# A change to a kernel

A Trainium2 kernel in Tile for eight cores. Each change is traced through the code before it is run; then its result is given, and at the end why.

## The inputs

From the reference program:

~~~python
D_MODEL = 1024
BATCH = 1
SEQ = 1024
DEPTH = 1
NSA_HEADS = 8
NSA_KV_GROUPS = 2
NSA_GROUP = NSA_HEADS // NSA_KV_GROUPS
NSA_HEAD_DIM = 64
ROPE_DIM = NSA_HEAD_DIM // 4
ROPE_THETA = 500000.0
CMP_BLOCK = 32
CMP_STRIDE = 16
CMP_HIDDEN = 256
SLC_BLOCK = 64
SLC_TOPK = 16
WINDOW = 512
Q_BLOCK = 128
RET_HEADS = 4
RET_QK_DIM = 128
RET_V_DIM = 256
RET_CHUNK = 128
RET_ROPE_THETA = 10000.0
D_FF = 2816
CONV_WIDTH = 3
EPS = 1e-6
NEG = -1e30
NSA_Q_W = NSA_HEADS * NSA_HEAD_DIM
NSA_KV_W = NSA_KV_GROUPS * NSA_HEAD_DIM
RET_QK_W = RET_HEADS * RET_QK_DIM
RET_V_W = RET_HEADS * RET_V_DIM
IN_SPLITS = (NSA_Q_W, 6 * NSA_KV_W, 3 * NSA_HEADS, RET_QK_W, RET_QK_W, RET_V_W, RET_V_W, 2 * D_MODEL)
IN_PROJ_W = sum(IN_SPLITS)
kernel_name = 'hybrid_nsa_retention_convffn'
_drawn_inputs = setup_float32
def setup_float32(seed: int = 0) -> dict:
    key = jax.random.key(0)
    ks = jax.random.split(key, 20)
    f32 = jnp.float32
    L = DEPTH
    def nrm(k, shape, fan_in):
        return jax.random.normal(k, shape, f32) * (fan_in ** -0.5)
    def gain(k, shape):
        return 1.0 + 0.02 * jax.random.normal(k, shape, f32)
    return {
        'x': jax.random.normal(ks[0], (BATCH, SEQ, D_MODEL), f32),
        'norm_mix_w': gain(ks[1], (L, D_MODEL)),
        'w_in': nrm(ks[2], (L, D_MODEL, IN_PROJ_W), D_MODEL),
        'cmp_pe_k': 0.02 * jax.random.normal(ks[3], (L, CMP_BLOCK, NSA_HEAD_DIM), f32),
        'cmp_w1_k': nrm(ks[4], (L, CMP_BLOCK * NSA_HEAD_DIM, CMP_HIDDEN), CMP_BLOCK * NSA_HEAD_DIM),
        'cmp_w2_k': nrm(ks[5], (L, CMP_HIDDEN, NSA_HEAD_DIM), CMP_HIDDEN),
        'cmp_pe_v': 0.02 * jax.random.normal(ks[6], (L, CMP_BLOCK, NSA_HEAD_DIM), f32),
        'cmp_w1_v': nrm(ks[7], (L, CMP_BLOCK * NSA_HEAD_DIM, CMP_HIDDEN), CMP_BLOCK * NSA_HEAD_DIM),
        'cmp_w2_v': nrm(ks[8], (L, CMP_HIDDEN, NSA_HEAD_DIM), CMP_HIDDEN),
        'w_nsa_branch': nrm(ks[9], (L, NSA_Q_W, D_MODEL), NSA_Q_W),
        'ret_gn_w': gain(ks[10], (L, RET_HEADS, RET_V_DIM)),
        'w_ret_branch': nrm(ks[11], (L, RET_V_W, D_MODEL), RET_V_W),
        'w_mix_out': nrm(ks[12], (L, D_MODEL, D_MODEL), D_MODEL),
        'norm_ffn_w': gain(ks[13], (L, D_MODEL)),
        'w_ffn_up': nrm(ks[14], (L, D_MODEL, 2 * D_FF), D_MODEL),
        'ffn_conv_w': nrm(ks[15], (L, CONV_WIDTH, 2 * D_FF), CONV_WIDTH),
        'ffn_conv_b': 0.01 * jax.random.normal(ks[16], (L, 2 * D_FF), f32),
        'w_ffn_down': nrm(ks[17], (L, D_FF, D_MODEL), D_FF),
        'norm_final_w': gain(ks[18], (D_MODEL,)),
    }
def setup_float32(seed=0):
    import zlib
    import numpy as np
    out = dict(_drawn_inputs(seed))
    spreads = {}
    factors = {'norm_mix_w': 3.577,
     'cmp_pe_k': 64.0,
     'cmp_pe_v': 64.0,
     'ret_gn_w': 8.0,
     'norm_ffn_w': 11.746,
     'ffn_conv_b': 24.031,
     'norm_final_w': 8.435}
    for name, (base, spread) in spreads.items():
        noise = np.random.default_rng([zlib.crc32(name.encode()), seed]).standard_normal(out[name].shape)
        drawn = base * np.exp(spread * noise) if base else spread * noise
        out[name] = jnp.asarray(drawn.astype(out[name].dtype))
    for name, factor in factors.items():
        out[name] = (out[name] * factor).astype(out[name].dtype)
    return out
def setup_inputs():
    return {k: jnp.asarray(v).astype(jnp.bfloat16) for k, v in setup_float32(0).items()}
~~~

## The kernel

This version passes the check below. Parts that the changes do not touch are left out, as marked.

~~~python
import numpy as np
import ml_dtypes
from contextlib import ExitStack
import concourse.bass as bass
import concourse.tile as tile
from concourse import mybir
from concourse.kernels.custom_comms.operand import get_peer_info
from concourse.libnrt import ArmIdentity
BF = mybir.dt.bfloat16
F32 = mybir.dt.float32
ACT = mybir.ActivationFunctionType
ALU = mybir.AluOpType
AX = mybir.AxisListType
NPBF = ml_dtypes.bfloat16
S = 1024
EPS = 1e-6
NEG = -1e30
FF = 352
GROUPS = [list(range(8))]
def input_shard_spec():
    q = ("core_b", "hbm")
    return {
        "cmp_w1_k": (None, None, q),
        "cmp_w1_v": (None, None, q),
        "cmp_w2_k": (None, q, None),
        "cmp_w2_v": (None, q, None),
    }
def _rope(dim, theta):
    half = dim // 2
    inv = np.power(np.float32(theta), -np.arange(half, dtype=np.float32) / half)
    ang = np.arange(S, dtype=np.float32)[:, None] * inv[None, :].astype(np.float32)
    return np.cos(ang).astype(np.float64), np.sin(ang).astype(np.float64)
# ... lines 33 to 57 left out
        ret[h, 0], ret[h, 1] = cr * qd, sr * qd
        ret[h, 2], ret[h, 3] = cr * kd, sr * kd
    pick = np.zeros((3, 3, S))
    for b in range(3):
        pick[b, b] = 1.0
    valid0 = (p >= 31).astype(np.float32)[:, None]
    return dict(
        ident=ident.astype(NPBF), masks=masks.astype(NPBF), cmp_ct=cmp_bias.T.astype(NPBF).copy(),
        rope_n=rope_n.astype(np.float32).copy(), ret=ret.reshape(8, 2 * 64, S).astype(NPBF),
        valid0=valid0, pick=pick.astype(NPBF),
    )
def _peer(arm, rank):
    want = arm.logical - arm.logical % 8 + rank
    node = arm.node_id_4
    dst = next(a for a in (ArmIdentity(node * 128 + k, n=256) for k in range(128)) if a.logical == want)
    return get_peer_info(arm.pa, dst.pa), get_peer_info(dst.pa, arm.pa)
def kernel(tc, ins, outs):
    nc = tc.nc
    T = {k: nc.inline_tensor(v, name="tab_" + k) for k, v in _tables().items()}
    x = ins["x"][0]
    w_in = ins["w_in"][0].rearrange("(k p) c -> p k c", p=128)
    out = outs[0][0]
    pid = nc.sync.snap(nc.sync.partition_id())
    grp = nc.sync.snap(pid // 4)
    rh = nc.sync.snap(pid // 2)
    rside = nc.sync.snap(pid % 2)
    gp2 = nc.gpsimd.snap((nc.gpsimd.partition_id() // 2) * 2)
    apid = nc.scalar.snap(nc.scalar.partition_id())
    vpid = nc.vector.snap(nc.vector.partition_id())
    vg4 = nc.vector.snap((vpid // 4) * 4)
    mm = nc.tensor.matmul
    V, A, PE = nc.vector, nc.scalar, nc.tensor
    D = nc.sync.dma_start
    DA = nc.scalar.dma_start
    K = tc.keep_in_program_order
    def KD(**k):
        return K(D(**k))
    def KA(**k):
        return K(DA(**k))
    es = ExitStack()
    with es:
        W = es.enter_context(tc.sbuf_pool(name="W", bufs=1))
        psA = es.enter_context(tc.psum_pool(name="psA", bufs=4))
        psB = es.enter_context(tc.psum_pool(name="psB", bufs=1))
        psC = es.enter_context(tc.psum_pool(name="psC", bufs=2))
        psD = es.enter_context(tc.psum_pool(name="psD", bufs=1))
        def bank(shape=(128, 512), dt=F32):
            return psA.tile(list(shape), dt, name="bank", tag="bank")
        def fbank(shape=(128, 512), dt=F32):
            return psB.tile(list(shape), dt, name="fbank", tag="fbank")
        def cbank(shape=(128, 512), dt=F32):
            return psC.tile(list(shape), dt, name="cbank", tag="cbank")
        def dbank(shape=(128, 512), dt=F32):
            return psD.tile(list(shape), dt, name="dbank", tag="dbank")
        streams = iter(range(100))
        def exchange(dst, src, pat, how, ns=3000):
            with tc.collective(replica_groups=GROUPS, shared_outs=[dst], sems=1, stream=next(streams)) as cc:
                (recv,) = cc.sems
                inc = cc.remote_dma_broadcast_einops(dst, src, remote_sem=recv, **{how: pat})
                cc.wait_inc(recv, inc, acquire=[dst], expected_ns=ns)
        def allgather(dst, src, ns=3000):
            exchange(dst, src, "R p f -> S p R f", "repeat", ns)
        def gather(pairs):
            with tc.collective(replica_groups=GROUPS, shared_outs=[d for d, _ in pairs], sems=len(pairs), stream=next(streams)) as cc:
                incs = [cc.remote_dma_broadcast_einops(d, s_, remote_sem=sem, repeat="R p f -> S p R f") for (d, s_), sem in zip(pairs, cc.sems)]
                for (d, _), sem, inc in zip(pairs, cc.sems, incs):
                    cc.wait_inc(sem, inc, acquire=[d], expected_ns=1000)
        def wt(shape, name, dt=BF, pool=None, **k):
            return (pool or W).tile(list(shape), dt, name=name, **k)
# ... lines 127 to 129 left out
        cmp_tc = msk[:, 768:1280].rearrange("p (i c) -> p i c", c=64)
        wret = wt([128, 8, 1024], "wret", tag="wret")
        wnsa = wt([128, 4, 1024], "wnsa")
        wmix = wt([128, 8, 1024], "wmix")
        wup = wt([128, 8, 2, FF], "wup")
        orT = wt([128, 8, 128], "orT")
        hTa = wt([128, 8, 4, 128], "hTa", tag="bigA")
        hTb = wt([128, 8, 4, 128], "hTb", tag="bigB")
        xT = wt([128, 8, 128], "xT")
        ones_bf = wt([128, 128], "ones_bf")
        cvec = wt([8, FF], "cvec")
        nvec = wt([8, 128], "nvec")
        cvT = wt([128, 3, 8], "cvT", F32)
# ... lines 143 to 150 left out
        X = half.enter_context(tc.sbuf_pool(name="X", bufs=3))
        E = early.enter_context(tc.sbuf_pool(name="E", bufs=1))
# ... lines 153 to 169 left out
        cmp_ct = wt([128, S], "cmp_ct", pool=S1)
        def wslice(dst, off, n):
            KD(out=dst, in_=w_in[:, :, bass.ds(off, n)])
        ks = wt([128, 4, 256], "ks", pool=S1)
        kw = wt([128, 4, 256], "kw", pool=S1)
# ... lines 175 to 177 left out
        V.memset(kc[:], 0.0)
        KD(out=xt[:], in_=x[bass.ds(pid * 128, 128), :])
        DA(out=ident[:], in_=T["ident"][:, :])
        DA(out=wnm[:], in_=ins["norm_mix_w"][0].rearrange("(k p) -> k p", p=128))
        for k in range(0, 8, 4):
            KD(out=wkv[:, k:k + 4], in_=w_in[:, k:k + 4, 512:1280])
        KD(out=tabk[:], in_=T["rope_n"][:, bass.ds(pid, 1), :])
        wslice(wq3[:, :, 0:64], pid * 64, 64)
        wslice(wq3[:, :, 64:192], pid * 128 + 2328, 128)
        with nc.allow_non_contiguous_dma(reason="three gate columns"):
            wslice(wq3[:, :, 192:195], pid * 3 + 1280, 3)
# ... lines 189 to 192 left out
        V.tensor_scalar(out=ssq[:], in0=ssq[:], scalar1=1.0 / 1024, scalar2=EPS, op0=ALU.mult, op1=ALU.add)
        nc.gpsimd.tensor_tensor(out=ssq[:], in0=ssq[:], in1=cneg[:, 0:1], op=ALU.pow)
        tp = cbank((128, 8), BF)
# ... lines 196 to 207 left out
        def hT(k, c):
            return (hTa, hTb)[k // 4][:, c * 4:(c + 1) * 4, k % 4, :]
        def hTt(k, i):
            return (hTa, hTb)[k // 4][:, i, k % 4, :]
# ... lines 212 to 214 left out
        KD(out=gate[0:1, 0:1], in_=hTa[0:1, 7, 0, 0:1])
        wslice(wqr[:], rside * 512 + rh * 128 + 1304, 128)
        KD(out=tabq[:], in_=T["rope_n"][:, :, :])
        KD(out=msk[:], in_=T["masks"][:, :])
        KD(out=ks[64:67], in_=T["pick"][1].rearrange("p (r t) -> p r t", r=4))
        KD(out=kw[64:67], in_=T["pick"][2].rearrange("p (r t) -> p r t", r=4))
        KD(out=kc[64:67, :], in_=T["pick"][0, :, 0:128])
        KD(out=gate[0:1, 2:3], in_=hTb[0:1, 7, 0, 0:1])
        KD(out=pe2[:, 0:64], in_=ins["cmp_pe_k"][0])
        KD(out=pe2[:, 64:128], in_=ins["cmp_pe_v"][0])
# ... lines 225 to 228 left out
        KD(out=tabr[0:64], in_=T["ret"][bass.ds(pid, 1), :, :].rearrange("o (a p) s -> p (o a) s", p=64))
        V.tensor_copy(out=tabr[64:128], in_=tabr[0:64])
        wslice(wgr[:], pid * 128 + 3352, 128)
        wslice(wgm[:], pid * 256 + 4376, 256)
        KD(out=gnwb[:], in_=ins["ret_gn_w"][0].rearrange("h e -> (h e)")[None, bass.ds(pid * 128, 128)].to_broadcast([128, 128]))
        KD(out=cmp_ct[:], in_=T["cmp_ct"][:, :])
        KD(out=valid0[:], in_=T["valid0"][:, :])
        KD(out=cvec[0:6, :], in_=ins["ffn_conv_w"][0].rearrange("j (g c) -> (j g) c", g=2)[:, bass.ds(pid * FF, FF)])
        KD(out=cvec[6:8, :], in_=ins["ffn_conv_b"][0].rearrange("(g c) -> g c", g=2)[:, bass.ds(pid * FF, FF)])
        KD(out=nvec[:], in_=ins["norm_ffn_w"][0].rearrange("(k p) -> k p", p=128))
        def rope16(buf, tab, shape):
            t1 = X.tile(list(shape) + [16], F32, name="rp1", bufs=2)
            t2 = X.tile(list(shape) + [16], F32, name="rp2", bufs=2)
            V.tensor_tensor(out=t1[:], in0=buf[..., 0:16], in1=tab[0], op=ALU.mult)
            V.tensor_tensor(out=t2[..., 0:8], in0=buf[..., 8:16], in1=tab[1], op=ALU.mult)
            V.tensor_tensor(out=t2[..., 8:16], in0=buf[..., 0:8], in1=tab[2], op=ALU.mult)
            V.tensor_tensor(out=buf[..., 0:16], in0=t1[:], in1=t2[:], op=ALU.add)
# ... lines 246 to 253 left out
        V.tensor_copy(out=kvs[:, :, 0, :], in_=p0[:, :, 2, :])
        V.tensor_copy(out=kvs[:, :, 1, :], in_=p1[:, :, 1, :])
# ... lines 256 to 265 left out
        tp = cbank((128, 2, 2, 128), BF)
# ... lines 267 to 269 left out
        V.tensor_copy(out=snd[:, :, 0:2, :], in_=tp[:])
# ... lines 271 to 279 left out
        for kk in range(2):
            for i in range(8):
                for k in range(kk * 4, kk * 4 + 4):
                    mm(pq[i // 2][:, i % 2, 0:195], lhsT=hTt(k, i), rhs=wq3[:, k, 0:195], start=(k == 0 and i % 2 == 0), stop=(k == 7), skip_group_check=True)
        for i in range(0, 8, 2):
            p = pq[i // 2]
# ... lines 286 to 293 left out
        marks = {}
        qk = wt([128, 2, S], "qk", pool=S1)
        qr, kr = qk[:, 0, :], qk[:, 1, :]
        qkm = wt([128, S], "qkm", pool=S1)
        def ret_rope(t1, t2, c):
            cs = slice(c * 512, (c + 1) * 512)
            p2 = bank()
            with tc.issue_after(marks["s1"].ins):
                mm(p2[:], lhsT=swap_r, rhs=t1[:], start=True, stop=False)
                mm(p2[:], lhsT=ident[:], rhs=t2[:], start=False, stop=True)
            A.copy(out=qkm[:, cs], in_=p2[:])
        def ret_proj():
            pend = []
            for c in range(2):
                p = (dbank, cbank)[c]()
                for k in range(8):
                    mm(p[:], lhsT=wqr[:, k, :], rhs=hT(k, c), start=(k == 0), stop=(k == 7))
                    yield
                raw = X.tile([128, 512], BF, name="raw")
                A.copy(out=raw[:], in_=p[:])
                cs = slice(c * 512, (c + 1) * 512)
                t1 = X.tile([128, 512], BF, name="t1")
                t2 = X.tile([128, 512], BF, name="t2")
                V.tensor_tensor(out=t1[:], in0=raw[:], in1=tabr[:, 1, cs], op=ALU.mult)
                V.tensor_tensor(out=t2[:], in0=raw[:], in1=tabr[:, 0, cs], op=ALU.mult)
                pend.append((t1, t2, c))
            for _ in range(10):
                yield
            ret_rope(*pend[0])
            yield
            ret_rope(*pend[1])
            with tc.collective(replica_groups=GROUPS, shared_outs=[qk[:]], sems=1, stream=next(streams)) as cc:
                (recv,) = cc.sems
                for arm in tc.SwitchCoreId([mybir.EngineType.Pool], n=256):
                    rank = arm.logical % 8
                    for r in (rank ^ 1, rank):
                        to, _ = _peer(arm, r)
                        cc.remote_dma(qk[:, rank % 2, :], qkm[:], remote_sem=recv, pid=to.peer_pid, routing_id=to.peer_routing_id, dma_engine_mask=to.peer_dma_mask)
                    total = sum(bin(_peer(arm, r)[1].peer_dma_mask).count("1") for r in (rank ^ 1, rank))
                    cc.wait_inc(recv, total, acquire=[qk[:]], expected_ns=3000)
            while True:
                yield
        cmpT = wt([128, S], "cmpT", pool=S1)
        vsw = wt([128, 8, 2, 65], "vsw", pool=S1)
        vc = wt([128, 65], "vc", pool=S1)
        V.memset(vc[:], 0.0)
        V.memset(vc[:, 64:65], 2.0)
        V.memset(vsw[:, :, :, 64:65], 2.0)
        def pick(a, rows=slice(0, 128)):
            return kvall[rows, :, a, :]
        V.tensor_copy(out=ks[0:64].rearrange("p a (r t) -> p (a r) t", t=128), in_=pick(0, slice(0, 64)))
        V.tensor_copy(out=kw[0:64].rearrange("p a (r t) -> p (a r) t", t=128), in_=pick(0, slice(64, 128)))
        A.copy(out=cmpT[:].rearrange("p (r t) -> p r t", r=8), in_=pick(1))
        A.copy(out=vsw[:, :, :, 0:64], in_=pick(2).rearrange("p r (b d) -> p r b d", b=2))
        ksf = ks[:].rearrange("p r t -> p (r t)")
        kwf = kw[:].rearrange("p r t -> p (r t)")
        rp = ret_proj()
        def step(g, n=1):
            for _ in range(n):
                next(g)
        def loads():
            for k in range(0, 8, 2):
                KA(out=wret[:, k:k + 2], in_=ins["w_ret_branch"][0].rearrange("(k p) c -> p k c", p=128)[:, k:k + 2, :])
                yield
            for k in range(0, 4, 2):
                KA(out=wnsa[:, k:k + 2], in_=ins["w_nsa_branch"][0].rearrange("(k p) c -> p k c", p=128)[:, k:k + 2, :])
                yield
            for k in range(0, 8, 2):
                KA(out=wmix[:, k:k + 2], in_=ins["w_mix_out"][0].rearrange("(k p) c -> p k c", p=128)[:, k:k + 2, :])
                yield
            up_src = ins["w_ffn_up"][0].rearrange("(k p) (g c) -> p k g c", p=128, g=2)
            for k in range(0, 8, 4):
                for g in range(2):
                    KA(out=wup[:, k:k + 4, g], in_=up_src[:, k:k + 4, g, bass.ds(apid * FF, FF)])
                    yield
            while True:
                yield
        ld = loads()
        grs = wt([128, 8, 128], "grs", pool=S1)
        gms = wt([128, 2, 8, 128], "gms", pool=S1)
        gnwh = wt([128, 128], "gnwh", pool=S1)
        V.tensor_scalar(out=gnwh[:], in0=gnwb[:], scalar1=0.5, scalar2=None, op0=ALU.mult)
        def filler():
            for h in range(2):
                p = fbank((128, 4, 128))
                for z in range(4):
                    for k in range(8):
                        mm(p[:, z, :], lhsT=hTt(k, h * 4 + z), rhs=wgr[:, k, :], start=(k == 0), stop=(k == 7))
                        if k % 4 == 3:
                            yield
                th = X.tile([128, 4, 128], BF, name="th", bufs=2)
                A.activation(out=th[:], in_=p[:], func=ACT.Tanh, scale=0.5)
                gc = X.tile([128, 4, 128], BF, name="gc", bufs=2)
                g1 = X.tile([128, 4, 128], BF, name="g1", bufs=2)
                A.copy(out=gc[:], in_=p[:])
                V.scalar_tensor_tensor(out=g1[:], in0=th[:], scalar=1.0, in1=gc[:], op0=ALU.add, op1=ALU.mult)
                V.tensor_tensor(out=grs[:, h * 4:h * 4 + 4, :], in0=g1[:], in1=gnwh[:].rearrange("p (o f) -> p o f", o=1).to_broadcast([128, 4, 128]), op=ALU.mult)
            for g in range(2):
                for c in range(2):
                    p = (fbank, dbank)[c * g]()
                    for k in range(8):
                        mm(p[:], lhsT=wgm[:, k, g * 128:(g + 1) * 128], rhs=hT(k, c), start=(k == 0), stop=(k == 7))
                        yield
                    A.activation(out=gms[:, g, c * 4:c * 4 + 4, :], in_=p[:].rearrange("p (s t) -> p s t", t=128), func=ACT.Tanh, scale=0.5)
            while True:
                yield
        fl_ = [filler()]
        def fill(n=1):
            for _ in range(n):
                next(fl_[0])
        mx = wt([128, 8, 3, 2], "mx", F32, pool=S1)
        nmx = wt([128, 8, 67], "nmx", pool=S1)
# ... lines 406 to 408 left out
        def s1(i):
            q = qz[:, i * 128:(i + 1) * 128]
            jobs = []
            for b, key in ((1, ksf), (2, kwf)):
                blocks = list(range(0 if b == 1 else max(0, i - 4), i + 1))
                for n, a in enumerate(range(0, len(blocks), 4)):
                    bl = blocks[a:a + 4]
                    if b == 2 and len(blocks) == 5:
                        bl = blocks[0:3] if n == 0 else blocks[3:5]
                    def job(bl=bl, b=b, key=key, n=n):
                        p = bank()
                        wdt = 128 * len(bl)
                        masks = [(bi, m_diag) for bi in range(len(bl)) if bl[bi] == i]
                        if b == 2 and i - 4 in bl:
                            masks.append((bl.index(i - 4), m_far))
                        marks["s1"] = mm(p[:, 0:wdt], lhsT=q, rhs=key[:, bl[0] * 128:bl[0] * 128 + wdt], start=True, stop=not masks)
                        for z, (bi, m_) in enumerate(masks):
                            mm(p[:, bi * 128:(bi + 1) * 128], lhsT=ident[:], rhs=m_, start=False, stop=(z == len(masks) - 1))
                        V.reduce_max(out=mx[:, i, b, n:n + 1], in_=p[:, 0:wdt], axis=AX.X)
                    jobs.append(job)
            return jobs
        def s1c(i):
            with tc.high_priority():
                q = qz[:, i * 128:(i + 1) * 128]
                p = cbank((128, 64))
                mm(p[:], lhsT=q, rhs=kc[:, 0:64], start=True, stop=False)
                mm(p[:], lhsT=ident[:], rhs=cmp_tc[:, i, :], start=False, stop=True)
                V.reduce_max(out=mx[:, i, 0, 0:1], in_=p[:], axis=AX.X)
        def put_max(h0):
            with tc.high_priority():
                V.tensor_reduce(out=mx1[:, h0:h0 + 4, :], in_=mx[:, h0:h0 + 4], axis=AX.X, op=ALU.max)
                V.tensor_scalar(out=nmx[:, h0:h0 + 4, 64:67], in0=mx1[:, h0:h0 + 4, :], scalar1=-1.0, scalar2=None, op0=ALU.mult)
                p = cbank((67, 512))
                for z in range(4):
                    marks["max"] = mm(p[:, z * 128:(z + 1) * 128], lhsT=nmx[:, h0 + z, :], rhs=ident[:], start=True, stop=True)
                V.tensor_copy(out=qa[64:67, h0 * 128:h0 * 128 + 512], in_=p[64:67, :])
        def s2(c):
            jobs = []
            for j in range(8):
                for b, key, P in ((1, ksf, Ps), (2, kwf, Pw)):
# ... lines 449 to 452 left out
                    def job(b=b, key=key, P=P, j=j, lo=lo, hi=hi):
                        p = bank()
                        masks = []
                        if lo == j * 128:
                            masks.append((0, m_diagT))
                        if b == 2 and (j + 4) * 128 >= lo and (j + 5) * 128 <= hi:
                            masks.append(((j + 4) * 128 - lo, m_farT))
                        marks["s2"] = mm(p[:, 0:hi - lo], lhsT=key[:, j * 128:(j + 1) * 128], rhs=qa[:, lo:hi], start=True, stop=not masks)
                        for z, (o, m_) in enumerate(masks):
                            mm(p[:, o:o + 128], lhsT=ident[:], rhs=m_, start=False, stop=(z == len(masks) - 1))
                        A.activation(out=P[j][:, lo - j * 128:hi - j * 128], in_=p[:, 0:hi - lo], func=ACT.Exp, scale=0.125)
                    jobs.append(job)
            def jobc():
                p = bank()
                mm(p[:], lhsT=kc[:], rhs=qa[:, c * 512:(c + 1) * 512], start=True, stop=False)
                mm(p[:], lhsT=ident[:], rhs=cmp_ct[:, c * 512:(c + 1) * 512], start=False, stop=True)
                A.activation(out=Pc[:, c * 512:(c + 1) * 512], in_=p[:], func=ACT.Exp, scale=0.125)
            return [jobc] + jobs
# ... lines 471 to 473 left out
        def pv(i):
            p = (cbank if i < 4 else bank)((128, 3, 65))
            for b, P, lo in ((1, Ps, 0), (2, Pw, max(0, i - 4))):
                for j in range(lo, i + 1):
                    with tc.issue_after(marks["s2"].ins):
                        mm(p[:, b, :], lhsT=P[j][:, (i - j) * 128:(i - j + 1) * 128], rhs=vsw[:, j, b - 1, :], start=(j == lo), stop=(j == i))
            with tc.issue_after(marks["s2"].ins):
                mm(p[:, 0, :], lhsT=Pc[:, i * 128:(i + 1) * 128], rhs=vc[:], start=True, stop=True)
            V.reciprocal(out=rec[:, i, :], in_=p[:, :, 64])
            V.scalar_tensor_tensor(out=coef[:, i, :], in0=gt[:, i, :], scalar=1.0, in1=rec[:, i, :], op0=ALU.add, op1=ALU.mult)
            if i == 0:
                V.tensor_tensor(out=coef[:, 0, 0:1], in0=coef[:, 0, 0:1], in1=valid0[:], op=ALU.mult)
            oa = X.tile([128, 64], F32, name="oa")
            if True:
                V.tensor_scalar(out=oa[:], in0=p[:, 0, 0:64], scalar1=coef[:, i, 0:1], scalar2=None, op0=ALU.mult)
            V.scalar_tensor_tensor(out=oa[:], in0=p[:, 1, 0:64], scalar=coef[:, i, 1:2], in1=oa[:], op0=ALU.mult, op1=ALU.add)
            V.scalar_tensor_tensor(out=oas[:, i, :], in0=p[:, 2, 0:64], scalar=coef[:, i, 2:3], in1=oa[:], op0=ALU.mult, op1=ALU.add)
        oret = wt([128, 8, 128], "oret", F32, pool=S1)
        st6 = wt([128, 8, 6], "st6", F32, pool=S1)
# ... lines 493 to 495 left out
        def retention():
            for n in range(9):
                if n < 8:
                    ns = slice(n * 128, (n + 1) * 128)
                    p = bank((128, 128))
                    mm(p[:], lhsT=kr[:, ns], rhs=qr[:, ns], start=True, stop=True)
                    scs[n] = X.tile([128, 128], BF, name="sc")
                    V.tensor_tensor(out=scs[n][:], in0=p[:], in1=causal01, op=ALU.mult)
                    if n < 7:
                        pk = cbank((128, 128), BF)
                        PE.transpose(pk[:], kr[:, ns], ident[:])
                        krts[n] = X.tile([128, 128], BF, name="krt")
                        A.copy(out=krts[n][:], in_=pk[:])
                yield
                if n:
                    m = n - 1
                    ms = slice(m * 128, (m + 1) * 128)
                    po = bank((128, 128))
                    mm(po[:], lhsT=scs[m][:], rhs=vr[:, m, :], start=True, stop=(m == 0))
                    if m < 7:
                        mm(state[:], lhsT=krts[m][:], rhs=vr[:, m, :], start=(m == 0), stop=(m == 6), skip_group_check=True)
                    if m:
                        mm(po[:], lhsT=qr[:, ms], rhs=sbfs[m][:], start=False, stop=True)
                    if m < 7:
                        sbfs[m + 1] = X.tile([128, 128], BF, name="sbf")
                        A.copy(out=sbfs[m + 1][:], in_=state[:])
                    yield
                    V.bn_stats(out=st6[:, m, :], in_=po[:])
                    A.copy(out=oret[:, m, :], in_=po[:])
                    V.bn_aggr(out=stats[:, m, :], in_=st6[:, m, :])
            while True:
                yield
        hb = wt([128, 64], "hb", F32, pool=S1)
        g1 = wt([128, 64], "cg1", F32, pool=S1)
# ... lines 530 to 533 left out
        def compress():
# ... lines 535 to 538 left out
            for l in range(32):
                mm(ph[:, 0:63], lhsT=w1[:, l, :], rhs=cmpT[:, l:l + 62 * 16 + 1:16], start=(l == 0), stop=(l == 31), skip_group_check=True)
            for l in range(32):
                mm(ph[:, 63:64], lhsT=w1[:, l, :], rhs=peT[:, l:l + 1], start=(l == 0), stop=(l == 31), skip_group_check=True)
            V.tensor_copy(out=g1[:], in_=ph[:])
            V.tensor_scalar(out=hb[:], in0=g1[:], scalar1=g1[:, 63:64], scalar2=None, op0=ALU.add)
            V.tensor_tensor(out=g1[:], in0=hb[:], in1=hb[:], op=ALU.mult)
            V.tensor_scalar(out=g1[:], in0=g1[:], scalar1=0.044715, scalar2=1.0, op0=ALU.mult, op1=ALU.add)
            V.tensor_tensor(out=g1[:], in0=g1[:], in1=hb[:], op=ALU.mult)
            A.activation(out=g2[:], in_=g1[:], func=ACT.Tanh, scale=0.7978845608028654)
            V.tensor_scalar(out=hb[:], in0=hb[:], scalar1=0.5, scalar2=None, op0=ALU.mult)
            V.scalar_tensor_tensor(out=hid[:], in0=g2[:], scalar=1.0, in1=hb[:], op0=ALU.add, op1=ALU.mult)
            step(rp, 4)
            pc = cbank((128, 64))
            mm(pc[:], lhsT=w2[:], rhs=hid[:], start=True, stop=True)
            V.tensor_copy(out=csend[:], in_=pc[:])
            allgather(call[:], csend[:], 0)
# ... lines 556 to 563 left out
            for job in s1(i):
                job()
                step(rp, 1 if job is None else 2)
            if i == 2:
                compress()
        stall = wt([128, 8, 16], "stall", F32, pool=S1)
        pw = []
        sth = wt([128, 2, 8], "sth", F32, pool=S1)
        def group_stats():
            V.tensor_scalar(out=sth[:, 0, :], in0=stats[:, :, 0], scalar1=-0.5, scalar2=None, op0=ALU.mult)
            V.tensor_scalar(out=sth[:, 1, :], in0=stats[:, :, 1], scalar1=0.5, scalar2=0.5 * EPS, op0=ALU.mult, op1=ALU.add)
            allgather(stall[:], sth[:].rearrange("p a b -> p (a b)"), 0)
        mean = wt([128, 8], "mean", F32, pool=S1)
        var = wt([128, 8], "var", F32, pool=S1)
        dif = wt([128, 8], "dif", F32, pool=S1)
        st2 = wt([128, 2, 2, 8], "st2", F32, pool=S1)
        def group_norm():
            G = nc.gpsimd
            G.tensor_copy(out=st2[:].rearrange("p r a b -> p r (a b)"), in_=stall[:, bass.ds(gp2, 2), :])
            G.tensor_tensor(out=dif[:], in0=st2[:, 0, 0, :], in1=st2[:, 1, 0, :], op=ALU.subtract)
            G.tensor_tensor(out=dif[:], in0=dif[:], in1=dif[:], op=ALU.mult)
            G.tensor_tensor(out=var[:], in0=st2[:, 0, 1, :], in1=st2[:, 1, 1, :], op=ALU.add)
            G.tensor_tensor(out=var[:], in0=var[:], in1=dif[:], op=ALU.add)
            G.tensor_tensor(out=var[:], in0=var[:], in1=cneg[:], op=ALU.pow)
            G.tensor_tensor(out=mean[:], in0=st2[:, 0, 0, :], in1=st2[:, 1, 0, :], op=ALU.add)
            pw.append(G.tensor_tensor(out=mean[:], in0=mean[:], in1=var[:], op=ALU.mult))
        rt = retention()
        for z, job in enumerate(s1(4) + s1(5)):
            job()
            step(rp, 1)
            if z % 2:
                fill(1)
        step(rp, 8)
        for z, job in enumerate(s1(6) + s1(7)):
            job()
            step(rt, 2)
            fill(1)
            if z % 2:
                next(ld)
        step(rt, 20)
        group_stats()
        early.close()
        L = half.enter_context(tc.sbuf_pool(name="L", bufs=1, reuse_waits="tile"))
        Ps = [wt([128, S - 128 * j], f"Ps{j}", pool=L) for j in range(8)]
        Pw = [wt([128, min(640, S - 128 * j)], f"Pw{j}", pool=L) for j in range(8)]
        Pc = wt([128, S], "Pc", pool=L)
        cs_ = wt([128, 64], "cs_", pool=S1)
        with tc.high_priority():
            with nc.allow_low_precision(reason="bf16 operand of the next matmul"):
                V.tensor_reduce(out=cs_[:], in_=call[:, bass.ds(vg4, 4), :].rearrange("p r c -> p c r"), axis=AX.X, op=ALU.add)
            V.tensor_copy(out=kc[0:64, 0:63], in_=cs_[0:64, 0:63])
            tp = cbank((64, 128), BF)
            PE.transpose(tp[:], cs_[:], ident[:])
            V.tensor_copy(out=vc[0:63, 0:64], in_=tp[0:63, 64:128])
        fill(8)
        for i in range(8):
            s1c(i)
            if i % 3 == 0:
                next(ld)
        fill(2)
        put_max(0)
        fill(4)
        put_max(4)
        fill(2)
        group_norm()
        ors = wt([128, 8, 128], "ors", pool=L)
        orx = wt([128, 8, 128], "orx")
        for z, job in enumerate(s2(0) + s2(1)):
            job()
            if z % 3 == 2:
                fill(1)
            if z % 2 == 0 and z < 16:
                i = z // 2
                on = X.tile([128, 128], BF, name="on")
                V.tensor_scalar(out=on[:], in0=oret[:, i, :], scalar1=var[:, i:i + 1], scalar2=mean[:, i:i + 1], op0=ALU.mult, op1=ALU.add)
                V.tensor_tensor(out=ors[:, i, :], in0=on[:], in1=grs[:, i, :], op=ALU.mult)
            if z == 15:
                exchange(orx[:], ors[:], "R p S f -> S p R f", "rearrange")
            if z >= 11 and z % 2 and z < 19:
                pv((z - 11) // 2)
            if z in (21, 23, 25):
                pv((z - 13) // 2)
            if z < 12:
                next(ld)
        pv(7)
        for _ in range(12):
            next(ld)
        oax = wt([128, 8, 64], "oax")
        exchange(oax[:], oas[:], "R p S f -> S p R f", "rearrange")
        fill(40)
        gm = wt([128, 8, 2, 128], "gm")
        exchange(gm[:], gms[:], "R p g S f -> S p R g f", "rearrange", 1000)
        gmf = gm[:].rearrange("p r g t -> p (r g) t")
        tp = cbank((128, 4, 8), BF)
        for a in range(3):
            n = min(128, FF - a * 128)
            PE.transpose(tp[0:n, a, :], cvec[:, a * 128:a * 128 + n], ident[0:8, 0:8])
        PE.transpose(tp[:, 3, :], nvec[:], ident[0:8, 0:8])
        A.copy(out=cvT[:, 0:2], in_=tp[:, 0:2])
        A.copy(out=cvT[0:96, 2], in_=tp[0:96, 2])
        A.copy(out=wnf[:], in_=tp[:, 3])
        for k in range(8):
            A.activation(out=wup[:, k], in_=wup[:, k], func=ACT.Copy, scale=wnf[:, k:k + 1])
        pas, pbs = [], []
        for z in range(2):
            tp = cbank((128, 4, 128), BF)
            for k in range(4):
                PE.transpose(tp[:, k, :], orx[:, z * 4 + k, :], ident[:])
            V.tensor_copy(out=orT[:, z * 4:z * 4 + 4, :], in_=tp[:])
        for z in range(2):
            pb = bank((128, 4, 128))
            for c in range(4):
                c0 = (z * 4 + c) * 128
                for k in range(8):
                    mm(pb[:, c, :], lhsT=wret[:, k, c0:c0 + 128], rhs=orT[:, k, :], start=(k == 0), stop=(k == 7))
            pbs.append(pb)
        mbs = []
        mbb = wt([128, 4, 4, 128], "mbb", F32, tag="bigB")
        for z in range(2):
            mb = mbb[:, z]
            V.scalar_tensor_tensor(out=mb, in0=gmf[:, 8 + z * 4:12 + z * 4, :], scalar=1.0, in1=pbs[z][:], op0=ALU.add, op1=ALU.mult)
            mbs.append(mb)
        oaT = wt([128, 4, 128], "oaT")
        tp = cbank((128, 4, 128), BF)
        oaf = oax[:].rearrange("p r f -> p (r f)")
        for k in range(4):
            PE.transpose(tp[:, k, :], oaf[:, k * 128:(k + 1) * 128], ident[:])
        V.tensor_copy(out=oaT[:], in_=tp[:])
        for z in range(2):
            pa = bank((128, 4, 128))
            for c in range(4):
                c0 = (z * 4 + c) * 128
                for k in range(4):
                    mm(pa[:, c, :], lhsT=wnsa[:, k, c0:c0 + 128], rhs=oaT[:, k, :], start=(k == 0), stop=(k == 3))
            pas.append(pa)
        half.close()
        S2 = es.enter_context(tc.sbuf_pool(name="S2", bufs=1, reuse_waits="tile"))
        X = es.enter_context(tc.sbuf_pool(name="X2", bufs=3, reuse_waits="tile"))
        wfin = wt([128, 1024], "wfin", pool=S2)
        wdn = [wt([128, 8, 1024], f"wdn{j}", pool=S2) for j in range(3)]
        dn_src = ins["w_ffn_down"][0].rearrange("(r q) c -> q r c", q=FF)
        def load_down(j):
            n = min(128, FF - j * 128)
            for r in range(0, 8, 2):
                KD(out=wdn[j][0:n, r:r + 2, :], in_=dn_src[j * 128:j * 128 + n, r:r + 2, :])
        mT = wt([128, 8, 128], "mT", pool=S2)
        for z in range(2):
            ma = X.tile([128, 4, 128], F32, name="ma", bufs=2)
            V.scalar_tensor_tensor(out=ma[:], in0=gmf[:, z * 4:z * 4 + 4, :], scalar=1.0, in1=pas[z][:], op0=ALU.add, op1=ALU.mult)
            V.tensor_tensor(out=mT[:, z * 4:z * 4 + 4, :], in0=ma[:], in1=mbs[z], op=ALU.add)
        x1 = wt([128, 8, 128], "x1", pool=S2)
        x1all = [wt([128, 8, 4, 128], f"x1all{z}", tag=("bigA", "bigB")[z]) for z in range(2)]
        pss = dbank((128, 128))
        sqs = []
        def add_sq(z):
            for c in range(2):
                k = z * 2 + c
                mm(pss[:], lhsT=ones_bf[:], rhs=sqs[z][:, c, :], start=(k == 0), stop=(k == 7), skip_group_check=True)
        pairs = []
        px = [cbank((128, 4, 128)) for _ in range(2)]
        for c in range(8):
            for k in range(4):
                mm(px[c // 4][:, c % 4, :], lhsT=wmix[:, k, c * 128:(c + 1) * 128], rhs=mT[:, k, :], start=(k == 0 and c % 4 == 0), stop=False, skip_group_check=True)
        for z in range(4):
            p = px[z // 2][:, (z % 2) * 2:(z % 2) * 2 + 2, :]
            for c in range(z * 2, z * 2 + 2):
                for k in range(4, 8):
                    mm(px[c // 4][:, c % 4, :], lhsT=wmix[:, k, c * 128:(c + 1) * 128], rhs=mT[:, k, :], start=False, stop=(k == 7), skip_group_check=True)
            x1q = X.tile([128, 2, 128], BF, name="x1q", bufs=4)
            V.scalar_tensor_tensor(out=x1[:, z * 2:z * 2 + 2, :], in0=p, scalar=0.5, in1=xT[:, z * 2:z * 2 + 2, :], op0=ALU.mult, op1=ALU.add)
            A.activation(out=x1q[:], in_=x1[:, z * 2:z * 2 + 2, :], func=ACT.Square)
            sqs.append(x1q)
            if z:
                add_sq(z - 1)
            pairs.append((x1all[z // 2][:, :, (z % 2) * 2:(z % 2) * 2 + 2, :].rearrange("p r k t -> p r (k t)"), x1[:, z * 2:z * 2 + 2, :].rearrange("p k t -> p (k t)")))
        add_sq(3)
        rs = wt([128, 128], "rs", F32, pool=S2)
        rsall = wt([128, 8, 128], "rsall", F32, pool=S2)
        V.tensor_scalar(out=rs[:], in0=pss[:], scalar1=1.0 / 1024, scalar2=EPS, op0=ALU.mult, op1=ALU.add)
        V.reciprocal(out=rs[:], in_=rs[:])
        A.activation(out=rs[:], in_=rs[:], func=ACT.Sqrt)
        gather(pairs + [(rsall[:], rs[:])])
        KD(out=gate[0:1, 1:2], in_=x1all[1][0:1, 7, 0, 0:1])
        load_down(0)
        load_down(1)
        load_down(2)
        KD(out=wfin[:], in_=ins["norm_final_w"][None, :].to_broadcast([128, 1024]))
        act = [wt([128, 8, 128], f"act{j}", pool=S2) for j in range(3)]
        actx = [wt([128, 8, 128], f"actx{j}", pool=S2) for j in range(3)]
        for j in range(3):
            n = min(128, FF - j * 128)
            cvs = []
            for g in range(2):
                u = X.tile([128, 1026], BF, name="u", bufs=2)
                K(V.memset(u[:, 0:2], 0.0))
                pp = [bank(), bank()]
                for z in range(2):
                    if j == 0:
                        for k in range(z * 4, z * 4 + 4):
                            for c in range(2):
                                mm(pp[c][0:n], lhsT=wup[:, k, g, j * 128:j * 128 + n], rhs=x1all[k // 4][:, c * 4:c * 4 + 4, k % 4, :], start=(k == 0), stop=(k == 7))
                    else:
                        c = z
                        for k in range(8):
                            mm(pp[c][0:n], lhsT=wup[:, k, g, j * 128:j * 128 + n], rhs=x1all[k // 4][:, c * 4:c * 4 + 4, k % 4, :], start=(k == 0), stop=(k == 7))
                for c in range(2):
                    V.tensor_tensor(out=u[0:n, 2 + c * 512:514 + c * 512], in0=pp[c][0:n], in1=rsall[0:n, c * 4:c * 4 + 4, :].rearrange("p r t -> p (r t)"), op=ALU.mult)
                t = X.tile([128, S], F32, name="t", bufs=2)
                A.activation(out=t[0:n], in_=u[0:n, 2:1026], func=ACT.Identity, scale=cvT[0:n, j, 4 + g:5 + g], bias=cvT[0:n, j, 6 + g:7 + g])
                V.scalar_tensor_tensor(out=t[0:n], in0=u[0:n, 1:1025], scalar=cvT[0:n, j, 2 + g:3 + g], in1=t[0:n], op0=ALU.mult, op1=ALU.add)
                V.scalar_tensor_tensor(out=t[0:n], in0=u[0:n, 0:1024], scalar=cvT[0:n, j, g:g + 1], in1=t[0:n], op0=ALU.mult, op1=ALU.add)
                cvs.append(t)
            sg = X.tile([128, S], BF, name="sg", bufs=1)
            A.activation(out=sg[0:n], in_=cvs[0][0:n], func=ACT.Silu)
# ... lines 778 to 780 left out
        for n in range(2):
            for k in range(4):
                mm(po[n][:, k * 128:(k + 1) * 128], lhsT=x1[:, n * 4 + k, :], rhs=ident[:], start=(k == 0), stop=False, skip_group_check=True)
        for j in range(3):
            m = min(128, FF - j * 128)
            for r, n in [(r, n) for r in range(8) for n in range(2)] if j < 2 else [(r, n) for n in range(2) for r in range(8)]:
                    mm(po[n][:], lhsT=actx[j][0:m, r, :], rhs=wdn[j][0:m, r, n * 512:(n + 1) * 512], start=False, stop=(j == 2 and r == 7), skip_group_check=True)
        fs = wt([128, 2], "fs", F32, pool=S2)
        fr = wt([128, 1], "fr", F32, pool=S2)
        fo = wt([128, 1024], "fo", pool=S2)
        fall = wt([128, 8, 1024], "fall", tag="wret")
        for n in range(2):
            junk2 = X.tile([128, 512], BF, name="junk2", bufs=1)
            A.activation(out=junk2[:], in_=po[n][:], func=ACT.Square, accum_out=fs[:, n:n + 1])
        V.tensor_tensor(out=fr[:], in0=fs[:, 0:1], in1=fs[:, 1:2], op=ALU.add)
        V.tensor_scalar(out=fr[:], in0=fr[:], scalar1=1.0 / 1024, scalar2=EPS, op0=ALU.mult, op1=ALU.add)
        nc.gpsimd.tensor_tensor(out=fr[:], in0=fr[:], in1=cneg[:, 0:1], op=ALU.pow)
        for n in range(2):
            V.scalar_tensor_tensor(out=fo[:, n * 512:(n + 1) * 512], in0=po[n][:], scalar=fr[:], in1=wfin[:, n * 512:(n + 1) * 512], op0=ALU.mult, op1=ALU.mult)
        NP = 4
        pc_ = [slice(n * 1024 // NP, (n + 1) * 1024 // NP) for n in range(NP)]
        with tc.collective(replica_groups=GROUPS, shared_outs=[fall[:]], sems=NP, stream=next(streams)) as cc:
            for arm in tc.SwitchCoreId([mybir.EngineType.Pool], n=256):
                rank = arm.logical % 8
                to, _ = _peer(arm, 0)
                for n in range(NP):
                    cc.remote_dma(fall[:, rank, pc_[n]], fo[:, pc_[n]], remote_sem=cc.sems[n], pid=to.peer_pid, routing_id=to.peer_routing_id, dma_engine_mask=to.peer_dma_mask)
                if rank == 0:
                    total = sum(bin(_peer(arm, r)[1].peer_dma_mask).count("1") for r in range(8))
                    for n in range(NP):
                        cc.wait_inc(cc.sems[n], total, acquire=[fall[:, :, pc_[n]]])
        for n in range(NP):
            D(out=out.rearrange("(r p) f -> p r f", p=128)[:, :, pc_[n]], in_=fall[:, :, pc_[n]], cond=(pid == 0))
~~~

## The check

Each version is built for the chip and then run in the instruction-level simulator with its race detector on. The run must end, and the outputs must be finite and agree with the reference within bounds. A version can fail by a data race, a semaphore race, a deadlock, NaN or inf, wrong values, a read of memory that it has not written, or a refusal by the build. The simulator fills memory that was never written with NaN and refuses most reads of bytes that still belong to an earlier tile. Tile gives a tile its slot at its first write; tiles of one tag take their slots in the order in which the code first writes them, while other ready work may be reordered; a deadlock over slots is found when the kernel is built.

## Change 1, to the kernel above

~~~diff
--- before.py
+++ after.py
@@ -82,7 +82,6 @@
     rh = nc.sync.snap(pid // 2)
     rside = nc.sync.snap(pid % 2)
     gp2 = nc.gpsimd.snap((nc.gpsimd.partition_id() // 2) * 2)
-    apid = nc.scalar.snap(nc.scalar.partition_id())
     vpid = nc.vector.snap(nc.vector.partition_id())
     vg4 = nc.vector.snap((vpid // 4) * 4)
     mm = nc.tensor.matmul
@@ -351,24 +350,24 @@
         def step(g, n=1):
             for _ in range(n):
                 next(g)
-        def loads():
-            for k in range(0, 8, 2):
-                KA(out=wret[:, k:k + 2], in_=ins["w_ret_branch"][0].rearrange("(k p) c -> p k c", p=128)[:, k:k + 2, :])
-                yield
-            for k in range(0, 4, 2):
-                KA(out=wnsa[:, k:k + 2], in_=ins["w_nsa_branch"][0].rearrange("(k p) c -> p k c", p=128)[:, k:k + 2, :])
-                yield
-            for k in range(0, 8, 2):
-                KA(out=wmix[:, k:k + 2], in_=ins["w_mix_out"][0].rearrange("(k p) c -> p k c", p=128)[:, k:k + 2, :])
-                yield
+        pace = wt([1, 32], "pace")
+        def later_loads():
+            chunks = []
+            for k in range(8):
+                chunks.append((wret[:, k], ins["w_ret_branch"][0].rearrange("(k p) c -> p k c", p=128)[:, k, :], wret[0:1, k, 0:1]))
+            for k in range(4):
+                chunks.append((wnsa[:, k], ins["w_nsa_branch"][0].rearrange("(k p) c -> p k c", p=128)[:, k, :], wnsa[0:1, k, 0:1]))
+            for k in range(8):
+                chunks.append((wmix[:, k], ins["w_mix_out"][0].rearrange("(k p) c -> p k c", p=128)[:, k, :], wmix[0:1, k, 0:1]))
             up_src = ins["w_ffn_up"][0].rearrange("(k p) (g c) -> p k g c", p=128, g=2)
-            for k in range(0, 8, 4):
-                for g in range(2):
-                    KA(out=wup[:, k:k + 4, g], in_=up_src[:, k:k + 4, g, bass.ds(apid * FF, FF)])
-                    yield
-            while True:
-                yield
-        ld = loads()
+            for k in range(8):
+                chunks.append((wup[:, k], up_src[:, k, :, bass.ds(pid * FF, FF)], wup[0:1, k, 0, 0:1]))
+            KD(out=pace[0:1, 30:31], in_=qk[0:1, 0, 0:1])
+            KD(out=pace[0:1, 31:32], in_=qk[0:1, 1, 0:1])
+            for n, (dst, src, _) in enumerate(chunks):
+                if n > 1:
+                    KD(out=pace[0:1, n:n + 1], in_=chunks[n - 2][2])
+                KD(out=dst, in_=src)
         grs = wt([128, 8, 128], "grs", pool=S1)
         gms = wt([128, 2, 8, 128], "gms", pool=S1)
         gnwh = wt([128, 128], "gnwh", pool=S1)
@@ -594,12 +593,11 @@
             if z % 2:
                 fill(1)
         step(rp, 8)
+        later_loads()
         for z, job in enumerate(s1(6) + s1(7)):
             job()
             step(rt, 2)
             fill(1)
-            if z % 2:
-                next(ld)
         step(rt, 20)
         group_stats()
         early.close()
@@ -618,8 +616,6 @@
         fill(8)
         for i in range(8):
             s1c(i)
-            if i % 3 == 0:
-                next(ld)
         fill(2)
         put_max(0)
         fill(4)
@@ -643,11 +639,7 @@
                 pv((z - 11) // 2)
             if z in (21, 23, 25):
                 pv((z - 13) // 2)
-            if z < 12:
-                next(ld)
         pv(7)
-        for _ in range(12):
-            next(ld)
         oax = wt([128, 8, 64], "oax")
         exchange(oax[:], oas[:], "R p S f -> S p R f", "rearrange")
         fill(40)
@@ -681,14 +673,15 @@
         mbb = wt([128, 4, 4, 128], "mbb", F32, tag="bigB")
         for z in range(2):
             mb = mbb[:, z]
-            V.scalar_tensor_tensor(out=mb, in0=gmf[:, 8 + z * 4:12 + z * 4, :], scalar=1.0, in1=pbs[z][:], op0=ALU.add, op1=ALU.mult)
+            last = V.scalar_tensor_tensor(out=mb, in0=gmf[:, 8 + z * 4:12 + z * 4, :], scalar=1.0, in1=pbs[z][:], op0=ALU.add, op1=ALU.mult)
             mbs.append(mb)
         oaT = wt([128, 4, 128], "oaT")
         tp = cbank((128, 4, 128), BF)
         oaf = oax[:].rearrange("p r f -> p (r f)")
         for k in range(4):
             PE.transpose(tp[:, k, :], oaf[:, k * 128:(k + 1) * 128], ident[:])
-        V.tensor_copy(out=oaT[:], in_=tp[:])
+        with tc.issue_after(last.ins):
+            V.tensor_copy(out=oaT[:], in_=tp[:])
         for z in range(2):
             pa = bank((128, 4, 128))
             for c in range(4):
@@ -709,8 +702,9 @@
         mT = wt([128, 8, 128], "mT", pool=S2)
         for z in range(2):
             ma = X.tile([128, 4, 128], F32, name="ma", bufs=2)
-            V.scalar_tensor_tensor(out=ma[:], in0=gmf[:, z * 4:z * 4 + 4, :], scalar=1.0, in1=pas[z][:], op0=ALU.add, op1=ALU.mult)
-            V.tensor_tensor(out=mT[:, z * 4:z * 4 + 4, :], in0=ma[:], in1=mbs[z], op=ALU.add)
+            with tc.issue_after(last.ins):
+                V.scalar_tensor_tensor(out=ma[:], in0=gmf[:, z * 4:z * 4 + 4, :], scalar=1.0, in1=pas[z][:], op0=ALU.add, op1=ALU.mult)
+            last = V.tensor_tensor(out=mT[:, z * 4:z * 4 + 4, :], in0=ma[:], in1=mbs[z], op=ALU.add)
         x1 = wt([128, 8, 128], "x1", pool=S2)
         x1all = [wt([128, 8, 4, 128], f"x1all{z}", tag=("bigA", "bigB")[z]) for z in range(2)]
         pss = dbank((128, 128))
~~~

### Trace

1. Hunks in order.
 - H1 drops `apid`, a scalar-engine snap of the core number.
 - H2 replaces the generator `loads()` and `ld` by the tile `pace` ([1, 32], pool W, bf16 by default) and `later_loads()`. This touches `wret`, `wnsa`, `wmix`, `wup`, `pace`, `qk`, and moves the DMAs from `KA` to `KD`.
 - H3 calls `later_loads()` after `step(rp, 8)` and drops `next(ld)` from the s1(6)/s1(7) loop.
 - H4 and H5 drop `next(ld)` from the s1c loop, the s2 loop and after `pv(7)`.
 - H6 names the `mbb` writer `last` and puts the `oaT` copy under `issue_after(last.ins)`.
 - H7 puts the two `ma` instructions under `issue_after` and reassigns `last` to the `mT` add.

2. H1. The printed reader of `apid` was `bass.ds(apid * FF, FF)` in `loads`, now removed. The new slice is `bass.ds(pid * FF, FF)` inside `KD`, and `pid = nc.sync.snap(nc.sync.partition_id())` belongs to the queue that `KD` uses (`D = nc.sync.dma_start`). The register is on the right engine, and the offset is at most 7·352 = 2464, with 2464 + 352 = 2816 = D_FF.

3. H2, shapes and indices. `chunks` holds 8 + 4 + 8 + 8 = 28 entries.
 - n = 0: `wret[:, 0]` is [128, 1024], its source [128, 1024]. No pace DMA precedes it in its own trip.
 - n = 2: `pace[0:1, 2:3]` from `chunks[0][2]` = `wret[0:1, 0, 0:1]`, both [1, 1].
 - n = 14: `pace[0:1, 14:15]` from `chunks[12][2]`. Entry 12 is `wmix` k = 0, so the source is `wmix[0:1, 0, 0:1]`.
 - n = 27: source `chunks[25][2]` = `wup[0:1, 5, 0, 0:1]`; destination `wup[:, 7]`, [128, 2, 352], from `up_src[:, 7, :, ...]`, [128, 2, 352].
 The pace columns are 2 to 27, 30 and 31, inside 32. All ten-odd operand pairs are bf16, so no cast is asked of a hardware-generated DMA, which the Trainium skill permits only from GpSimd.

4. H2, coverage of the weights. Consumers use `wret[:, k]` for k 0..7, `wnsa` k 0..3, `wmix` k 0..7 and `wup[:, k, g, ...]` for k 0..7, g 0..1. Each chunk fills a whole k, both g included. Every byte read later has a writer traced before it, since the call in H3 stands above the `pbs`, `pas`, `px` and `wup` scaling code.

5. H2/H3, does the read of `qk` come before `qk` is written? `later_loads` reads `qk[0:1, 0, 0:1]` and `qk[0:1, 1, 0:1]`. The writer is the collective in `ret_proj`, reached after 16 + 10 + 1 = 27 yields, hence on the 28th `next`. Printed steps: `step(rp, 4)` in compress; the s1(4)+s1(5) loop has 4 + 4 = 8 jobs, one step each; then `step(rp, 8)`. That makes 20. The loop whose header is left out adds `2` per job; s1(0) to s1(3) have two jobs each (one for b = 1, one for b = 2), so four such trips would give 16 and a total of 36. The header is unseen, but `retention` starts in the next loop with `mm(p[:], lhsT=kr[:, ns], rhs=qr[:, ns]...)`, so `qk` must already be traced at this very point in the passing version. The change leaves those steps alone.

6. Are both halves of `qk` filled? Each core sends to `rank ^ 1` and `rank` into `qk[:, rank % 2, :]`. Slot 0 comes from the even core and slot 1 from the odd one. The wait counts both senders' increments and acquires `qk[:]`. Both probes therefore read received data, through the same acquired tile that the tensor engine reads.

7. The pace reads against later writers. `A.activation(out=wup[:, k], in_=wup[:, k], ...)` overwrites `wup[0:1, k, 0, 0:1]` for k = 0..5 after pace DMAs 22 to 27 read it. Can the overwrite race the read? The pace DMA is traced first and is an ordinary access of the tile, so the dependency tracker gives the activation a wait on it. `fall` takes the slot of tag "wret": its release needs all accessors of `wret`, pace DMAs 2 to 9 included, and the collective lists `fall` in `shared_outs`. `qk` itself gets no later writer except through pool reuse after `half.close()`, with the probes among its accessors.

8. Order on the sync queue. The Trainium skill says two DMAs on one queue are not ordered in their completion, so a pace DMA that reads a chunk needs a semaphore. `pace` n reads `chunks[n - 2]` bytes, a tracked read after write, so the wait is generated. Pace writes touch disjoint two-byte columns and nothing reads `pace`, so their relative order carries no data.

9. Can the sync queue block for ever? Queue after the call: two probes waiting on `qk`, 28 loads and 26 pace copies, then `gate[0:1, 1:2]` from `x1all[1]`, `load_down`, `wfin` and the output stores. The `qk` exchange hangs on `qkm` (PE, ACT) and on Pool sends; its inputs `wqr`, `tabr`, `hTa`, `hTb` were loaded by `KD` lines printed earlier. Each pace copy waits on a load two places ahead of it. `x1all` needs `wmix` and `wret`, which stand before the gate in the queue. Every wait points backwards in the list, so no cycle arises. Other cores run the same order.

10. The removed `KA` lines loaded only their own weights. ACT loses 18 DMA issues and no compute depended on their position. `next(ld)` has no printed use left.

11. H6, slots. Suspicion: the `oaT` copy held behind `last` keeps a psC bank while `last` needs one? `last` (z = 1) needs `pbs[1]`, `gm` and `mbb`. `pbs` needs `orT`, whose two `cbank` tiles come before the `oaT` transposes' tile in tag order and are freed by Vector copies outside the block. psA has 4 banks: `pbs` takes two, `pas` two. `mbb` shares tag "bigB" with `hTb`, whose last printed readers are the filler matmuls, needed anyway for `gms` and `gm`. None of these consumes `oaT`. The edge runs forward in the program, DVE to DVE.

12. H7. Trip 0: the `ma` op waits behind the z = 1 `mbb` op, then `last` becomes the z = 0 `mT` add. Trip 1: `ma` goes behind that add. `ma` has bufs=2, so trip 1 needs no slot from trip 0. Each `pas` read comes before the add that waits for its `ma`. The last value of `last` is not used again. Reading `.ins` from an instruction matches `marks["s1"].ins`.

13. Space: `pace` adds 64 bytes per partition before padding. The total cannot be formed from the printed lines, and the growth is small.

14. Weighing. No certain fault appears. The riskiest new accesses are the two reads of `qk` on the sync queue; they are closed by `cc.wait_inc(recv, total, acquire=[qk[:]], ...)`, traced by the time of the call, as `kr` in the next loop requires. What remains is the unseen space total and the omitted lines. The expectation is that the version builds, ends and agrees with the reference.

Verdict before the run: it passes the check (chance of passing: 88 in 100).

### Result

The version passed the check.

## Why change 1 passed

A near version read memory that it had not written, or went out of bounds:

~~~text
concourse.bass_interp.WorkerFailure: Worker process crashed during simulation: 1 (exit code 1), 2 (exit code 1), 3 (exit code 1), 4 (exit code 1), 5 (exit code 1), 6 (exit code 1), 7 (exit code 1), 8 (exit code 1)
Worker 1 raised RuntimeError: Attempt to read data for sbuf tensor qk_387 (id: 63) accessed memory that's uninitialized
(The other workers' errors are in this exception's `raised`, and on stderr.)
~~~

From that version to this one:

~~~diff
--- before.py
+++ after.py
@@ -588,5 +588,4 @@
             pw.append(G.tensor_tensor(out=mean[:], in0=mean[:], in1=var[:], op=ALU.mult))
         rt = retention()
-        later_loads()
         for z, job in enumerate(s1(4) + s1(5)):
             job()
@@ -595,4 +594,5 @@
                 fill(1)
         step(rp, 8)
+        later_loads()
         for z, job in enumerate(s1(6) + s1(7)):
             job()
~~~

The risk is the pair of probes at the head of the chain, `KD(out=pace[0:1, 30:31], in_=qk[0:1, 0, 0:1])` and its twin for column 31. Tile derives a read's wait from writers traced before it. `qk` is filled only by the collective at the end of `ret_proj`, whose `cc.wait_inc(recv, total, acquire=[qk[:]], expected_ns=3000)` executes nothing itself; it makes later accesses of `qk` wait for the count. The generator must therefore have been advanced past that collective before `later_loads()` is called.

The collective lies on the 28th `next` of `rp`: 16 matmul yields, 10 empty ones and one between the two `ret_rope` calls. After `compress` and the s1 loop above, the eight jobs of `s1(4) + s1(5)` and `step(rp, 8)` supply the last advances. The call stands after `step(rp, 8)`, just before the loop whose `step(rt, 2)` first reads `kr` and `qr`.

In the near version the call stood before the `s1(4) + s1(5)` loop. The message, an uninitialized read of `qk_387`, fits the probes being traced before the collective: no traced writer, no wait, unwritten bytes. The message does not name the reading instruction, but the moved call is the only difference in the diff, and the two probes are its only reads of `qk`, so they are the readers.

On a chip. No chip run of this version is shown, and a pass in the simulator leaves that open.

The trace in hindsight. Steps 5 and 6 decided it: they asked whether `qk` is written before the probes, placed the collective on the 28th `next`, and relied on `kr` being read in the very next loop. The near version's message confirms that this was the point that could break. Step 3's "All ten-odd operand pairs are bf16" is false: the function issues 28 loads and 26 pace copies plus 2 probes, 56 DMAs. Step 9's claim that `hTa` and `hTb` were loaded by printed `KD` lines is false: the printed `KD` lines only read them into `gate`, and what fills them stands in lines left out; the upper half of `tabr` is also written by a Vector copy. Step 10's "18 DMA issues" is false: `loads()` issued 4 + 2 + 4 + 4 = 14. Neither slip touches the verdict. Step 5 rested on a loop header that is left out, supported by the later read of `kr`. Step 13's space total could not be formed from the printed lines; the pass settles that the build accepts it.

To carry over. To carry over, when a change adds a read of a buffer that a generator fills, count the generator's steps up to the point of the call: Tile derives the read's wait for the data from a write, or an `acquire`, already traced there.
